# A change to a kernel

A Trainium2 kernel in Tile for eight cores. Each change is traced through the code before it is run; then its result is given, and at the end why.

## The inputs

From the reference program:

~~~python
D_MODEL = 1024
BATCH = 1
SEQ = 512
DEPTH = 1
GRID_W = 64
CTX_LEN = 256
N_HEADS = 8
QK_NOPE_DIM = 64
QK_ROPE_DIM = 32
V_HEAD_DIM = 64
Q_LORA_RANK = 384
KV_LORA_RANK = 256
ROPE_THETA = 10000.0
CONV_DIM = 512
CONV_WIDTH = 3
D_FF = 2816
Q_BLOCK = 128
EPS = 1e-6
ATTN_DIM = N_HEADS * V_HEAD_DIM
KV_END = KV_LORA_RANK
KR_END = KV_END + QK_ROPE_DIM
Q_END = KR_END + Q_LORA_RANK
CX_END = Q_END + CONV_DIM
CB_END = CX_END + CONV_DIM
CC_END = CB_END + CONV_DIM
GA_END = CC_END + D_MODEL
GC_END = GA_END + D_MODEL
IN_COLS = GC_END
kernel_name = 'hybrid_mla_shortconv_convffn_dit_block'
_drawn_inputs = setup_float32
def setup_float32(seed: int = 0) -> dict:
    key = jax.random.key(0)
    ks = jax.random.split(key, 24)
    L, D = DEPTH, D_MODEL
    def nrm(k, shape, fan_in, gain=1.0):
        return jax.random.normal(k, shape, jnp.float32) * (gain * fan_in ** -0.5)
    def norm_gain(k, shape):
        return 1.0 + 0.05 * jax.random.normal(k, shape, jnp.float32)
    def bias(k, shape):
        return 0.02 * jax.random.normal(k, shape, jnp.float32)
    return {
        'x': jax.random.normal(ks[0], (BATCH, SEQ, D), jnp.float32),
        'c': jax.random.normal(ks[1], (BATCH, D), jnp.float32),
        'ctx': jax.random.normal(ks[2], (BATCH, CTX_LEN, D), jnp.float32),
        'c_ctx': jax.random.normal(ks[3], (D,), jnp.float32),
        'w_ada': nrm(ks[4], (L, D, 6 * D), D, 0.5),
        'b_ada': bias(ks[5], (L, 6 * D)),
        'norm1_g': norm_gain(ks[6], (L, D)),
        'w_in': nrm(ks[7], (L, D, IN_COLS), D),
        'q_norm_g': norm_gain(ks[8], (L, Q_LORA_RANK)),
        'kv_norm_g': norm_gain(ks[9], (L, KV_LORA_RANK)),
        'w_uq': nrm(ks[10], (L, Q_LORA_RANK, N_HEADS * (QK_NOPE_DIM + QK_ROPE_DIM)), Q_LORA_RANK),
        'w_ukv': nrm(ks[11], (L, KV_LORA_RANK, N_HEADS * (QK_NOPE_DIM + V_HEAD_DIM)), KV_LORA_RANK),
        'conv_w': nrm(ks[12], (L, CONV_WIDTH, CONV_DIM), CONV_WIDTH),
        'conv_b': bias(ks[13], (L, CONV_DIM)),
        'w_attn_out': nrm(ks[14], (L, ATTN_DIM, D), ATTN_DIM),
        'w_conv_out': nrm(ks[15], (L, CONV_DIM, D), CONV_DIM),
        'w_o': nrm(ks[16], (L, D, D), D),
        'norm2_g': norm_gain(ks[17], (L, D)),
        'w_up': nrm(ks[18], (L, D, 2 * D_FF), D),
        'ffn_conv_w': nrm(ks[19], (L, CONV_WIDTH, 2 * D_FF), CONV_WIDTH),
        'ffn_conv_b': bias(ks[20], (L, 2 * D_FF)),
        'w_down': nrm(ks[21], (L, D_FF, D), D_FF),
        'final_g': norm_gain(ks[22], (D,)),
    }
def setup_float32(seed=0):
    import zlib
    import numpy as np
    out = dict(_drawn_inputs(seed))
    spreads = {}
    factors = {'ctx': 8.0,
     'c_ctx': 4.159,
     'norm1_g': 3.045,
     'q_norm_g': 8.0,
     'kv_norm_g': 8.0,
     'w_uq': 4.16,
     'conv_b': 26.147,
     'norm2_g': 3.579,
     'ffn_conv_b': 8.0}
    for name, (base, spread) in spreads.items():
        noise = np.random.default_rng([zlib.crc32(name.encode()), seed]).standard_normal(out[name].shape)
        drawn = base * np.exp(spread * noise) if base else spread * noise
        out[name] = __import__('jax').numpy.asarray(drawn.astype(out[name].dtype))
    for name, factor in factors.items():
        out[name] = (out[name] * factor).astype(out[name].dtype)
    return out
def setup_inputs():
    return {k: jnp.asarray(v).astype(jnp.bfloat16) for k, v in setup_float32(0).items()}
~~~

## The kernel

This version passes the check below. Lines that stand in the diff are not repeated here, as marked.

~~~python
import contextlib
import numpy as np
import ml_dtypes
from concourse import bass, mybir
AF = mybir.ActivationFunctionType
ALU = mybir.AluOpType
AX = mybir.AxisListType
BF = mybir.dt.bfloat16
F32 = mybir.dt.float32
R8 = ("core_a", "core_b", "hbm")
GROUPS = [list(range(8))]
EPS = 1e-6
def input_shard_spec():
    return {
        "w_ada": (None, R8, None),
        "c": (None, R8),
        "c_ctx": (R8,),
        "ctx": (None, R8, None),
        "conv_w": (None, None, R8),
        "conv_b": (None, R8),
        "w_down": (None, R8, None),
    }
def rope_tables():
    t = np.arange(512)
    inv = 10000.0 ** (-np.arange(0, 16, 2, dtype=np.float64) / 16)
    ang = np.stack([(t // 64)[:, None] * inv, (t % 64)[:, None] * inv], axis=1)
    cos = np.repeat(np.cos(ang)[:, :, None, :], 2, axis=2).reshape(512, 32)
    sin = np.sin(ang)
    sgn = np.stack([-sin, sin], axis=2).reshape(512, 32)
    tab = np.zeros((8, 128, 160))
    for r in range(8):
        own = slice(64 * r, 64 * r + 64)
        tab[r, 0:64, 0:64] = 1.0
        tab[r, 64:96, 0:64] = cos[own].T
        tab[r, 96:128, 0:64] = sgn[own].T
        tab[r, :, 0:64] *= 96 ** -0.5
        tab[r, 0:32, 64:128] = cos[own].T
        tab[r, 32:64, 64:128] = sgn[own].T
        tab[r, 0:32, 128:160] = 1.0
    dup = np.zeros((64, 128))
    for i in range(64):
        dup[i, 64 + i % 32] = 1.0
        dup[i, 96 + i % 32] = 1.0
    return tab.reshape(1024, 160), dup
def kernel(tc, ins, outs):
    nc = tc.nc
    out = outs[0]
    pid = nc.partition_id()
    tab_np, dup_np = rope_tables()
    tab_d = nc.inline_tensor(tab_np.astype(np.float32), name="ropetab")
    dup_d = nc.inline_tensor(dup_np.astype(np.float32), name="krdup")
    id_d = nc.inline_tensor(np.eye(128).astype(ml_dtypes.bfloat16), name="ident")
    V, S, T, G = nc.vector, nc.scalar, nc.tensor, nc.gpsimd
    def after(a, b):
        tc.add_manual_dep(a.ins, b.ins.name,
                          mybir.DependencyInfo(mybir.DependencyClass.Sync, mybir.DependencyReason.DATA),
                          reason="order of issue")
    def exchange(*parts):
        dsts = [p[0] for p in parts]
        with tc.collective(replica_groups=GROUPS, shared_outs=dsts, sems=len(parts)) as cc:
            incs = [cc.remote_dma_broadcast_einops(d, s, remote_sem=cc.sems[i], **{form: pat})
                    for i, (d, s, form, pat) in enumerate(parts)]
            for i, d in enumerate(dsts):
                cc.wait_inc(cc.sems[i], incs[i], acquire=[d])
    with tc.manual_schedule(engines={mybir.EngineType.SP, mybir.EngineType.PE, mybir.EngineType.DVE, mybir.EngineType.Activation, mybir.EngineType.Pool}), tc.sbuf_pool(name="sb", bufs=1) as sb, \
            contextlib.ExitStack() as stack:
        pools = [stack.enter_context(tc.tile_pool(name="ps", bufs=1, space=bass.MemoryType.PSUM)), 4]
        def big(name, rows=128):
            return pools[0].tile([rows, 1024], F32, name=name, tag="big", bufs=2)
        def bank(name, dt=F32):
            return pools[0].tile([128, 512 if dt == F32 else 1024], dt, name=name, tag="bank", bufs=pools[1])
        def st(shape, name, dt=BF, **kw):
            return sb.tile(shape, dt, name=name, **kw)
        xr = st([96, 1024], "xr")
        ada = st([128, 6144], "ada", tag="ada")
        ccol = st([128, 2], "ccol")
        ident = st([128, 128], "ident_sb")
        prm = st([80, 128], "prm")
        wmk = st([128, 8, 320], "wmk")
        wmq = st([128, 8, 384], "wmq")
        loc = st([128, 160], "loc", F32)
        dup = st([64, 128], "dup", F32)
        wuq = st([128, 3, 768], "wuq", tag="rcv0")
        wukv = st([128, 2, 1024], "wukv", tag="rcv1")
        wc = st([128, 8, 3, 64], "wc")
        wg = st([128, 8, 2, 128], "wg")
        cw = st([8, 352], "cw")
        cw2 = st([4, 64], "cw2")
        wao = st([128, 4, 1024], "wao")
        wco = st([128, 4, 1024], "wco")
        wo = st([128, 8, 1024], "wo")
        wup = st([128, 8, 704], "wup", tag="fall1")
        wdn = st([128, 3, 1024], "wdn")
        w_in = ins["w_in"][0].rearrange("(k p) f -> p k f", p=128)
# ... lines 95 to 108 stand in the diff
        sy(out=prm[75:77], in_=ins["kv_norm_g"].rearrange("o (t f) -> (o t) f", f=128))
        sy(out=prm[56:64], in_=ins["norm2_g"].rearrange("o (t f) -> (o t) f", f=128))
        sy(out=prm[64:72], in_=ins["final_g"].rearrange("(t f) -> t f", f=128))
        dmy = st([1, 8], "dmy", F32)
        def table(i, func):
            S.activation(dmy[:, i:i + 1], epst[0:1], func)
        ones = st([128, 128], "ones")
        epst = st([128, 1], "epst", F32)
        zer = st([128, 512], "zer")
        pr = st([64, 514], "pr")
        V.memset(zer[:], 0.0)
        V.memset(ones[:], 1.0)
        V.memset(epst[:], EPS)
        V.memset(pr[:, 0:1], 0.0)
        V.memset(pr[:, 513:514], 0.0)
        wcount = [0]
        def warm(n):
            wcount[0] += 1
            b = bank(f"warm{wcount[0]}")
            for i in range(n):
                T.matmul(b[:], zer[:, 0:128], zer[:], start=True, stop=True)
        warm(9)
        ch = st([128, 2], "ch", F32)
        ce = st([128, 2], "ce", F32)
        scf = st([128, 2], "scf", F32)
        schl = st([128, 2, 2], "schl")
        V.tensor_scalar(ch[:], ccol[:], -1.0, 80.0, ALU.mult, ALU.min)
        S.activation(ce[:], ch[:], AF.Exp)
        table(0, AF.Sqrt)
        V.tensor_scalar(ce[:], ce[:], 1.0, None, ALU.add)
        V.reciprocal(ce[:], ce[:])
        V.tensor_tensor(scf[:], ce[:], ccol[:], ALU.mult)
        V.tensor_copy(schl[:, 0], scf[:])
        V.tensor_tensor(schl[:, 1], scf[:], schl[:, 0], ALU.subtract)
        def mod_part(name, t0, n, nv):
            mp = bank("mp_" + name)
            for t in range(n):
                for j in range(nv):
                    T.matmul(mp[:, nv * t:nv * t + nv], ada[:, (t0 + t) * 128:(t0 + t + 1) * 128], schl[:, j, 0:nv], start=(j == 0), stop=(j == nv - 1))
            part = st([128, nv * n], "part_" + name, F32)
            allp = st([128, 8, nv * n], "allp_" + name, F32)
            red = st([128, n, nv], "red_" + name, F32)
            trig = V.tensor_copy(part[:], mp[:, 0:nv * n])
# ... lines 152 to 162 stand in the diff
        fb = ins["ffn_conv_b"]
        for j in range(2):
            sy(out=cw[4 * j:4 * j + 3], in_=fw[:, bass.ds(pid * 352 + 2816 * j, 352)])
            sy(out=cw[4 * j + 3:4 * j + 4], in_=fb[:, bass.ds(pid * 352 + 2816 * j, 352)])
        junk = st([96, 1024], "junk")
        rsx = st([96, 1], "rsx", F32)
        dgh = st([96, 2, 96], "dgh")
        S.activation(junk[:], xr[:], AF.Square, scale=1.0 / 32, accum_out=rsx[:])
        S.activation(rsx[:], rsx[:], AF.Sqrt, bias=epst[0:96])
        V.reciprocal(rsx[:], rsx[:])
        V.tensor_scalar(dgh[:, 0], ident[0:96, 0:96], rsx[:], None, ALU.mult)
        V.scalar_tensor_tensor(dgh[:, 1], ident[0:96, 0:96], rsx[:], dgh[:, 0], ALU.mult, ALU.subtract)
        warm(2)
        xo = bank("xo", BF)
        xoT = st([128, 8, 64], "xoT")
# ... lines 178 to 190 stand in the diff
        V.tensor_copy(pc[:, 0:77], pt[:, 0:77])
        for h in range(2):
            G.tensor_copy(wmk[:, :, 288:320].rearrange("p k (a h j) -> p k a h j", a=2, h=2)[:, :, :, h],
                          wmk[:, :, 256:288].rearrange("p k (a h j) -> p k a h j", a=2, h=2)[:, :, :, 1 - h])
        reduce_a()
        modu = st([128, 2, 8, 2], "modu", F32)
        V.tensor_tensor(modu[:].rearrange("p c t v -> p (c t) v"), red[:],
                        pc[:, 0:16].unsqueeze(2).broadcast_to([128, 16, 2]), ALU.add)
# ... lines 199 to 217 stand in the diff
        regions = [(lk, wmk, 0, 128, 0, 96), (lk, wmk, 128, 128, 96, 96), (lk, wmk, 256, 64, 192, 96),
                   (lq, wmq, 0, 128, 0, 64), (lq, wmq, 128, 128, 64, 64), (lq, wmq, 256, 128, 128, 64)]
        for lp, w, c0, m, o0, n in regions:
            for k in range(8):
                T.matmul(lp[0:m, o0:o0 + n], w[:, k, c0:c0 + m], hl[:, k, 0:n], start=(k == 0), stop=(k == 7))
        sqk = st([128, 192], "sqk")
        sqq = st([128, 192], "sqq")
        krt = st([64, 96], "krt", F32)
        chi = st([128, 384], "chi")
        clo = st([128, 384], "clo")
        def hilo(lp, i0, n, g, o0):
            V.tensor_scalar(chi[:, o0:o0 + n], lp[:, i0:i0 + n], pc[:, g:g + 1], None, ALU.mult)
            V.scalar_tensor_tensor(clo[:, o0:o0 + n], lp[:, i0:i0 + n], pc[:, g:g + 1], chi[:, o0:o0 + n], ALU.mult, ALU.subtract)
        S.activation(sqk[:], lk[:, 0:192], AF.Square, scale=1.0 / 16)
        V.tensor_tensor(krt[:], lk[0:64, 192:288], loc[0:64, 64:160], ALU.mult)
        hilo(lk, 0, 96, 75, 0)
        hilo(lk, 96, 96, 76, 96)
        S.activation(sqq[:], lq[:, 0:192], AF.Square, scale=384 ** -0.5)
        for k in range(3):
            hilo(lq, 64 * k, 64, 72 + k, 192 + 64 * k)
        sp = bank("sp")
        sp2 = bank("sp2")
        for k in range(2):
            T.matmul(sp[:, 0:96], ones[:], sqk[:, 96 * k:96 * k + 96], start=(k == 0), stop=(k == 1))
        for k in range(2):
            T.matmul(sp[0:96, 96:97], sqk[:, 96 * k:96 * k + 96], ones[:, 0:1], start=(k == 0), stop=(k == 1))
        krp = bank("krp")
        T.matmul(krp[:, 0:96], dup[:], krt[:], start=True, stop=True)
        for k in range(3):
            T.matmul(sp2[:, 0:64], ones[:], sqq[:, 64 * k:64 * k + 64], start=(k == 0), stop=(k == 2))
        rsb = st([128, 160], "rsb", F32)
        rst = st([96, 1], "rst", F32)
        krs = st([128, 96], "krs")
        S.activation(rsb[:, 0:96], sp[:, 0:96], AF.Sqrt, bias=epst[:])
# ... lines 252 to 270 stand in the diff
            i = 0
            for cs in (chi, clo):
                for k in range(2):
                    T.matmul(kp[0:64, c0:c0 + 96], wukv[:, k, h * 128:h * 128 + 64], cs[:, 96 * k:96 * k + 96], start=(i == 0), stop=(i == 3))
                    i += 1
        kl = st([64, 8, 96], "kl")
        for j in range(2):
            V.tensor_tensor(kl[:, 4 * j:4 * j + 4, :], kp[0:64, 512 * j:512 * j + 384].rearrange("p (h t) -> p h t", t=96),
                            rsb[0:64, 0:96].unsqueeze(1).broadcast_to([64, 4, 96]), ALU.mult)
        vp = bank("vp")
        for k in range(2):
            T.matmul(vp[0:96, :].rearrange("p (h d) -> p h d", d=64), chi[:, 96 * k:96 * k + 96],
# ... lines 283 to 288 stand in the diff
            for cs in (chi, clo):
                for k in range(3):
                    T.matmul(qp[:, h * 64:h * 64 + 64], wuq2[:, k, h, :], cs[:, 192 + 64 * k:256 + 64 * k], start=(i == 0), stop=(i == 5))
                    i += 1
        ql = st([128, 8, 64], "ql")
        mq = V.tensor_tensor(ql[:], qp[:].rearrange("p (h t) -> p h t", t=64), tq[:].unsqueeze(1).broadcast_to([128, 8, 64]), ALU.mult)
        KT = st([128, 8, 96], "KT")
        qT = st([128, 8, 64], "qT")
        vv = st([96, 8, 64], "vv")
        exchange((KT[0:64], kl[:], "rearrange", "R p S t -> S p R t"),
                 (KT[64:128], krs[64:128, :], "repeat", "R p t -> S p R t"),
                 (vv[:], vl[:], "rearrange", "R p S t -> S p R t"),
                 (qT[:], ql[:], "rearrange", "R p S t -> S p R t"))
        dly = st([128, 512], "dly", F32)
        dl = S.copy(dly[:], ql[:].rearrange("p h t -> p (h t)"))
        chain = []
        wao_d = ins["w_attn_out"][0].rearrange("(k p) f -> p k f", p=128)
        wco_d = ins["w_conv_out"][0].rearrange("(k p) f -> p k f", p=128)
        wo_d = ins["w_o"][0].rearrange("(k p) f -> p k f", p=128)
# ... lines 308 to 322 stand in the diff
        h2 = hall[:].rearrange("p k r t -> p k (r t)")
        sbg = st([64, 512], "sbg")
        sx = st([64, 512], "sx")
        gt = st([128, 2, 512], "gt")
        zT = st([64, 8, 64], "zT")
        zall = st([128, 8, 64], "zall")
        gall = st([128, 8, 2, 64], "gall")
        def proj(name, w, m):
            p = bank(name)
# ... lines 332 to 383 stand in the diff
            if half == 0:
                gps[j] = bank(f"gp{j}")
            for k in range(4 * half, 4 * half + 4):
# ... lines 387 to 432 stand in the diff
        g1h = st([128, 8], "g1h", F32)
        V.tensor_scalar(g1h[:], modl[:, 0:8], 0.5, None, ALU.mult)
# ... lines 435 to 450 stand in the diff
            for m in range(4 * j, 4 * j + 4):
                for k in range(4):
                    T.matmul(ya[j][:, (m % 4) * 64:(m % 4) * 64 + 64], wao[:, k, m * 128:(m + 1) * 128], oall[:, 2 * k, :], start=(k == 0), stop=(k == 3))
            sl = slice(4 * j, 4 * j + 4)
            V.scalar_tensor_tensor(t1[:, 4 * j:4 * j + 4], g16[:, 4 * j:4 * j + 4], 1.0,
                                   ya[j][:, 0:256].rearrange("p (m t) -> p m t", t=64), ALU.add, ALU.mult)
            V.tensor_tensor(t1[:, sl], t1[:, sl], t2[:, sl], ALU.add)
        warm(3)
        x1T = st([128, 8, 64], "x1T", F32)
        sq1 = st([128, 8, 64], "sq1")
        xa = st([128, 8, 64], "xa", F32)
        wp = [bank("wp0"), bank("wp1")]
        for j in range(2):
            for m in range(4 * j, 4 * j + 4):
                for k in range(8):
                    T.matmul(wp[j][:, (m % 4) * 64:(m % 4) * 64 + 64], wo[:, k, m * 128:(m + 1) * 128], t1[:, k, :], start=(k == 0), stop=(k == 7))
            sl = slice(4 * j, 4 * j + 4)
            V.tensor_tensor(x1T[:, sl], wp[j][:, 0:256].rearrange("p (m t) -> p m t", t=64), g1h[:, sl].unsqueeze(2).broadcast_to([128, 4, 64]), ALU.mult)
            V.tensor_tensor(x1T[:, sl], x1T[:, sl], xoT[:, sl], ALU.add)
            S.activation(sq1[:, sl], x1T[:, sl], AF.Square, scale=1.0 / 32)
            V.tensor_tensor(xa[:, sl], x1T[:, sl], a2[:, sl].unsqueeze(2).broadcast_to([128, 4, 64]), ALU.mult)
        ssp = bank("ssp")
        for k in range(8):
            T.matmul(ssp[:, 0:64], ones[:], sq1[:, k, :], start=(k == 0), stop=(k == 7))
        warm(12)
        rs2 = st([128, 64], "rs2", F32)
        S.activation(rs2[:], ssp[:, 0:64], AF.Sqrt, bias=epst[:])
        table(4, AF.Silu)
        V.reciprocal(rs2[:], rs2[:])
        hf = st([128, 8, 64], "hf")
        hfa = [st([128, 4, 8, 64], f"hfa{j}") for j in range(2)]
        for j in range(2):
            sl = slice(4 * j, 4 * j + 4)
            V.tensor_tensor(xa[:, sl], xa[:, sl], rs2[:].unsqueeze(1).broadcast_to([128, 4, 64]), ALU.mult)
            V.tensor_tensor(hf[:, sl], xa[:, sl], modl[:, 8 + 4 * j:12 + 4 * j].unsqueeze(2).broadcast_to([128, 4, 64]), ALU.add)
        exchange(*[(hfa[j][:], hf[:, 4 * j:4 * j + 4], "repeat", "R p k t -> S p k R t") for j in range(2)])
        stack.close()
        pools[:] = [stack.enter_context(tc.tile_pool(name="ps2", bufs=1, space=bass.MemoryType.PSUM)), 8]
        act = st([128, 3, 512], "act")
        ups = {}
        def up_part(i, j, kh):
            w, c0 = widths[i], cols[i + 3 * j]
            if kh == 0:
                ups[i, j] = bank(f"up{i}_{j}")
# ... lines 495 to 528 stand in the diff
            for k in ks:
                w = widths[k]
                T.matmul(dps[c][:], wdn[0:w, k, c * 128:(c + 1) * 128], act[0:w, k, :], start=(k == 0), stop=(k == 2))
        up_part(0, 1, 0)
# ... lines 533 to 559 stand in the diff
            if c % 2:
# ... lines 561 to 578 stand in the diff
            T.matmul(nsp[0:64, 0:1], sq2[:, c, :], ones[:, 0:1], start=(c == 0), stop=(c == 7))
        rs3 = st([64, 1], "rs3", F32)
        S.activation(rs3[:], nsp[0:64, 0:1], AF.Sqrt, bias=epst[0:64])
        V.reciprocal(rs3[:], rs3[:])
        ot = bank("ot", BF)
        for c in range(8):
            T.transpose(ot[0:64, c * 128:(c + 1) * 128], x2b[:, c, :], ident[:])
        fin = st([64, 1024], "fin")
        V.tensor_scalar(fin[:, 0:512], ot[0:64, 0:512], rs3[:], None, ALU.mult)
        S.activation(fin[:, 512:1024], ot[0:64, 512:1024], AF.Copy, scale=rs3[:])
        fall = [st([64, 8, 512], f"fall{j}", tag=f"fall{j}") for j in range(2)]
        exchange(*[(fall[j][:], fin[:, 512 * j:512 * j + 512], "repeat", "R p f -> S p R f") for j in range(2)])
        for j in range(2):
            sy(out=out[0].rearrange("(r p) f -> p r f", p=64)[:, :, 512 * j:512 * j + 512], in_=fall[j][:])
~~~

## The check

Each version is built for the chip and then run in the instruction-level simulator with its race detector on. The run must end, and the outputs must be finite and agree with the reference within bounds. A version can fail by a data race, a semaphore race, a deadlock, NaN or inf, wrong values, a read of memory that it has not written, or a refusal by the build. The simulator fills memory that was never written with NaN and refuses most reads of bytes that still belong to an earlier tile. Tile gives a tile its slot at its first write; tiles of one tag take their slots in the order in which the code first writes them, while other ready work may be reordered; a deadlock over slots is found when the kernel is built.

## Change 1, to the kernel above

~~~diff
--- before.py
+++ after.py
@@ -95,14 +95,13 @@
         w_up = ins["w_up"][0].rearrange("(k p) f -> p k f", p=128)
         x = ins["x"][0]
         sy = nc.sync.dma_start
-        sy(out=ccol[:, 0:1], in_=ins["c"][:].rearrange("o p -> p o"))
-        sy(out=ccol[:, 1:2], in_=ins["c_ctx"][:].unsqueeze(1))
-        for j in range(2):
-            sy(out=ada[:, 1024 * j:1024 * j + 1024], in_=ins["w_ada"][0][:, 1024 * j:1024 * j + 1024])
+        G.dma_start(out=ccol[:, 0:1], in_=ins["c"][:].rearrange("o p -> p o"))
+        G.dma_start(out=ccol[:, 1:2], in_=ins["c_ctx"][:].unsqueeze(1))
+        sy(out=ada[:, 0:1024], in_=ins["w_ada"][0][:, 0:1024])
         sy(out=xr[0:64], in_=x[bass.ds(pid * 64, 64), :])
         sy(out=xr[64:96], in_=ins["ctx"][0])
+        sy(out=ada[:, 1024:2048], in_=ins["w_ada"][0][:, 1024:2048])
         sy(out=ident[:], in_=id_d[:])
-        sy(out=wmk[:, :, 0:288], in_=w_in[:, :, 0:288])
         sy(out=prm[0:48], in_=ins["b_ada"].rearrange("o (t f) -> (o t) f", f=128))
         sy(out=prm[48:56], in_=ins["norm1_g"].rearrange("o (t f) -> (o t) f", f=128))
         sy(out=prm[72:75], in_=ins["q_norm_g"].rearrange("o (t f) -> (o t) f", f=128))
@@ -152,11 +151,12 @@
             exchange((allp[:], part[:], "repeat", "R p f -> S p R f"))
             return lambda: V.tensor_reduce(red[:].rearrange("p t v -> p (t v)"), allp[:].rearrange("p r f -> p f r"), AX.X, ALU.add), red, trig
         reduce_a, red, mod_a = mod_part("a", 0, 16, 2)
-        first = sy(out=wmq[:], in_=w_in[:, :, 288:672])
-        after(first, mod_a)
+        after(sy(out=wmk[:, :, 0:288], in_=w_in[:, :, 0:288]), mod_a)
+        sy(out=wmq[:], in_=w_in[:, :, 288:672])
         sy(out=wukv[:], in_=ins["w_ukv"][0].rearrange("(k p) f -> p k f", p=128))
         sy(out=loc[:], in_=tab_d[bass.ds(pid * 128, 128), :])
         sy(out=dup[:], in_=dup_d[:])
+        sy(out=wuq[:], in_=ins["w_uq"][0].rearrange("(k p) f -> p k f", p=128))
         sy(out=cw2[0:3], in_=ins["conv_w"][0])
         sy(out=cw2[3:4], in_=ins["conv_b"][:])
         fw = ins["ffn_conv_w"][0]
@@ -178,13 +178,14 @@
         for k in range(8):
             T.transpose(xo[:, k * 64:(k + 1) * 64], xr[0:64, k * 128:(k + 1) * 128], ident[0:64, 0:64])
         ptx = big("ptx")
-        xnT = st([128, 8, 96], "xnT", F32)
         for k in range(8):
             c0 = 512 * (k // 4) + 96 * (k % 4)
             for j in range(2):
                 T.matmul(ptx[:, c0:c0 + 96], xr[:, k * 128:(k + 1) * 128], dgh[:, j], start=(j == 0), stop=(j == 1))
-        for j in range(2):
-            S.copy(xnT[:, 4 * j:4 * j + 4].rearrange("p k t -> p (k t)"), ptx[:, 512 * j:512 * j + 384])
+        px = [ptx[:, 512 * j:512 * j + 384].rearrange("p (k t) -> p k t", t=96) for j in range(2)]
+        xcT = st([128, 8, 32], "xcT", F32)
+        for j in range(2):
+            S.copy(xcT[:, 4 * j:4 * j + 4], px[j][:, :, 64:96])
         pc = st([128, 80], "pc", F32)
         pt = bank("pt_prm", BF)
         T.transpose(pt[:, 0:77], prm[0:77, :], ident[0:77, 0:77])
@@ -199,19 +200,21 @@
         a1 = st([128, 8, 2], "a1", F32)
         V.scalar_tensor_tensor(a1[:], modu[:, 1], 1.0, pc[:, 48:56].unsqueeze(2).broadcast_to([128, 8, 2]), ALU.add, ALU.mult)
         hl = st([128, 8, 96], "hl")
+        xnT = st([128, 8, 64], "xnT", F32)
         hct = st([128, 8, 32], "hct", F32)
         for j in range(2):
             sl = slice(4 * j, 4 * j + 4)
-            V.tensor_tensor(xnT[:, sl, 0:64], xnT[:, sl, 0:64], a1[:, sl, 0:1].broadcast_to([128, 4, 64]), ALU.mult)
-            G.tensor_tensor(hct[:, sl], xnT[:, sl, 64:96], a1[:, sl, 1:2].broadcast_to([128, 4, 32]), ALU.mult)
-            mh = V.tensor_tensor(hl[:, sl, 0:64], xnT[:, sl, 0:64], modu[:, 0, sl, 0:1].broadcast_to([128, 4, 64]), ALU.add)
+            V.tensor_tensor(xnT[:, sl], px[j][:, :, 0:64], a1[:, sl, 0:1].broadcast_to([128, 4, 64]), ALU.mult)
+            G.tensor_tensor(hct[:, sl], xcT[:, sl], a1[:, sl, 1:2].broadcast_to([128, 4, 32]), ALU.mult)
+            mh = V.tensor_tensor(hl[:, sl, 0:64], xnT[:, sl], modu[:, 0, sl, 0:1].broadcast_to([128, 4, 64]), ALU.add)
             G.tensor_tensor(hl[:, sl, 64:96], hct[:, sl], modu[:, 0, sl, 1:2].broadcast_to([128, 4, 32]), ALU.add)
         hall = st([128, 8, 8, 64], "hall", tag="fall0")
         exchange((hall[:], hl[:, :, 0:64], "repeat", "R p k t -> S p k R t"))
         V.tensor_copy(xoT[:].rearrange("p k t -> p (k t)"), xo[:, 0:512])
-        after(sy(out=wuq[:], in_=ins["w_uq"][0].rearrange("(k p) f -> p k f", p=128)), mh)
         for j in range(3):
-            sy(out=wc[:, :, j, :], in_=w_in[:, :, bass.ds(pid * 64 + 672 + 512 * j, 64)])
+            l = sy(out=wc[:, :, j, :], in_=w_in[:, :, bass.ds(pid * 64 + 672 + 512 * j, 64)])
+            if j == 0:
+                after(l, mh)
         sy(out=wg[:], in_=w_in[:, :, bass.ds(pid * 256 + 2208, 256)].rearrange("p k (c f) -> p k c f", c=2))
         warm(3)
         lk, lq = bank("lk"), bank("lq")
@@ -252,19 +255,19 @@
         S.activation(rst[:], sp[0:96, 96:97], AF.Sqrt, bias=epst[0:96])
         S.copy(krs[64:128, :], krp[64:128, 0:96])
         S.activation(rsb[:, 96:160], sp2[:, 0:64], AF.Sqrt, bias=epst[:])
-        table(1, AF.Tanh)
-        V.reciprocal(rst[:], rst[:])
-        V.reciprocal(rsb[:, 0:96], rsb[:, 0:96])
-        V.reciprocal(rsb[:, 96:160], rsb[:, 96:160])
+        onesf = st([128, 96], "onesf", F32)
+        G.memset(onesf[:], 1.0)
         tq = st([128, 64], "tq", F32)
-        V.tensor_tensor(tq[:], loc[:, 0:64], rsb[:, 96:160], ALU.mult)
+        G.tensor_tensor(rsb[:, 0:96], onesf[:], rsb[:, 0:96], ALU.divide)
+        G.tensor_tensor(rst[:], onesf[0:96, 0:1], rst[:], ALU.divide)
         wuq2 = st([128, 3, 8, 128], "wuq2")
         wq4 = wuq[:].rearrange("p k (n d) -> p k n d", d=96)
         for k in range(3):
-            (S.copy if k == 1 else V.tensor_copy)(wuq2[:, k, :, 0:96], wq4[:, k])
+            (V.tensor_copy if k == 1 else S.copy)(wuq2[:, k, :, 0:96], wq4[:, k])
             for h in range(2):
                 G.tensor_copy(wuq2[:, k, :, 96:128].rearrange("p n (a h j) -> p n a h j", a=2, h=2)[:, :, :, h],
                               wq4[:, k, :, 64:96].rearrange("p n (a h j) -> p n a h j", a=2, h=2)[:, :, :, 1 - h])
+        G.tensor_tensor(tq[:], loc[:, 0:64], rsb[:, 96:160], ALU.divide)
         kp = big("kp")
         for h in range(8):
             c0 = 512 * (h // 4) + 96 * (h % 4)
@@ -283,6 +286,7 @@
                      wukv[:, k, :].rearrange("p (h d) -> p h d", d=128)[:, :, 64:128], start=(k == 0), stop=(k == 1))
         vl = st([96, 8, 64], "vl")
         S.activation(vl[:].rearrange("p h d -> p (h d)"), vp[0:96, :], AF.Copy, scale=rst[:])
+        table(1, AF.Tanh)
         qp = bank("qp")
         for h in range(8):
             i = 0
@@ -308,15 +312,11 @@
         def loads(w, d, n):
             for j in range(0, w.shape[1], n):
                 chain.append(sy(out=w[:, j:j + n], in_=d[:, j:j + n]))
-        loads(wco, wco_d, 2)
-        for j in range(2):
-            chain.append(sy(out=ada[:, 2048 + 2048 * j:4096 + 2048 * j], in_=ins["w_ada"][0][:, 2048 + 2048 * j:4096 + 2048 * j]))
-        loads(wo, wo_d, 2)
-        loads(wao, wao_d, 2)
-        for j in range(2):
-            chain.append(sy(out=wup[:, :, 352 * j:352 * j + 352], in_=w_up[:, :, bass.ds(pid * 352 + 2816 * j, 352)]))
-        chain.append(sy(out=wdn[:, 0:2, :], in_=ins["w_down"][0][0:256].rearrange("(k p) f -> p k f", p=128)))
-        chain.append(sy(out=wdn[0:96, 2, :], in_=ins["w_down"][0][256:352]))
+        loads(wco, wco_d, 1)
+        for j in range(2, 6):
+            chain.append(sy(out=ada[:, 1024 * j:1024 * j + 1024], in_=ins["w_ada"][0][:, 1024 * j:1024 * j + 1024]))
+        loads(wo, wo_d, 1)
+        loads(wao, wao_d, 1)
         after(chain[0], dl)
         for i in range(3, len(chain)):
             after(chain[i], chain[i - 3])
@@ -332,52 +332,55 @@
             for k in range(8):
                 T.matmul(p[0:m, :], w[:, k], h2[:, k, :], start=(k == 0), stop=(k == 7))
             return p
-        pw2 = bank("pw2", BF)
-        T.transpose(pw2[0:64, 0:4], cw2[:], ident[0:4, 0:4])
-        w2c = st([64, 4], "w2c", F32)
-        V.tensor_copy(w2c[:], pw2[0:64, 0:4])
-        d2 = st([64, 3, 64], "d2")
-        for k in range(3):
-            V.tensor_scalar(d2[:, k, :], ident[0:64, 0:64], w2c[:, k:k + 1], None, ALU.mult)
-        cp = proj("cp", wc[:, :, 2, :], 64)
-        S.copy(sx[:], cp[0:64, :])
         widths = (128, 128, 96, 128, 128, 96)
         cols = (0, 128, 256, 352, 480, 608)
         pw = bank("pw", BF)
+        T.transpose(pw[0:64, 32:36], cw2[:], ident[0:4, 0:4])
+        for j in range(3):
+            T.transpose(pw[0:widths[j], j * 8:j * 8 + 8], cw[:, cols[j]:cols[j] + widths[j]], ident[0:8, 0:8])
+        w2c = st([64, 4], "w2c", F32)
+        V.tensor_copy(w2c[:], pw[0:64, 32:36])
+        d2 = st([64, 3, 64], "d2")
         fc = st([128, 3, 8], "fc", F32)
-        for j in range(3):
-            w = widths[j]
-            T.transpose(pw[0:w, j * 8:j * 8 + 8], cw[:, cols[j]:cols[j] + w], ident[0:8, 0:8])
-            V.tensor_copy(fc[0:w, j, :], pw[0:w, j * 8:j * 8 + 8])
-        dtap = st([128, 3, 3, 128], "dtap")
-        for j in range(3):
-            for k in range(3):
-                G.tensor_scalar(dtap[0:widths[j], j, k, :], ident[0:widths[j], :], fc[0:widths[j], j, k:k + 1], None, ALU.mult)
+        for k in range(3):
+            V.tensor_scalar(d2[:, k, :], ident[0:64, 0:64], w2c[:, k:k + 1], None, ALU.mult)
+            V.tensor_copy(fc[0:widths[k], k, :], pw[0:widths[k], k * 8:k * 8 + 8])
+        cp = proj("cp", wc[:, :, 2, :], 64)
+        S.copy(sx[:], cp[0:64, :])
+        dtap = st([96, 3, 128], "dtap")
+        for k in range(3):
+            G.tensor_scalar(dtap[:, k, :], ident[0:96, :], fc[0:96, 2, k:k + 1], None, ALU.mult)
         K2 = KT[:].rearrange("p r t -> p (r t)")
         Q2 = qT[:].rearrange("p r t -> p (r t)")
         nmx = st([128, 4], "nmx", F32)
         sm = st([128, 4], "sm", F32)
         rsm = st([128, 4], "rsm", F32)
         oT = st([64, 8, 64], "oT")
-        Ps = {}
+        Ps, ss, PTs = {}, {}, {}
         def scores(t):
             s = big(f"s{t}")
             for n0, n1 in ((0, 512), (512, 768)):
                 T.matmul(s[:, n0:n1], Q2[:, t * 128:(t + 1) * 128], K2[:, n0:n1], start=True, stop=True)
+            ss[t] = s
+        def soft(t):
+            s = ss[t]
             V.reduce_max(nmx[:, t:t + 1], s[:, 0:768], AX.X, negate=True)
             Ps[t] = st([128, 768], "P", tag="P", bufs=3)
             S.activation(Ps[t][:], s[:, 0:768], AF.Exp, bias=nmx[:, t:t + 1], accum_out=sm[:, t:t + 1])
-        def xproj():
-            xp = bank("xp")
-            for k in range(8):
-                T.matmul(xp[:], wc[:, k, 0:2, :].rearrange("p j f -> p (j f)"), h2[:, k, :], start=(k == 0), stop=(k == 7))
-            V.tensor_tensor(pr[:, 1:513], xp[0:64, :], sx[:], ALU.mult)
-            S.copy(sbg[:], xp[64:128, :])
+        def xproj(half):
+            if half == 0:
+                gps["x"] = bank("xp")
+            for k in range(4 * half, 4 * half + 4):
+                T.matmul(gps["x"][:], wc[:, k, 0:2, :].rearrange("p j f -> p (j f)"), h2[:, k, :], start=(k == 0), stop=(k == 7))
+        def zmul():
+            V.tensor_tensor(pr[:, 1:513], gps["x"][0:64, :], sx[:], ALU.mult)
+            S.copy(sbg[:], gps["x"][64:128, :])
         def zconv():
-            zp = bank("zp")
+            gps["z"] = bank("zp")
             for k in range(3):
-                T.matmul(zp[0:64, :], d2[:, k, :], pr[:, k:k + 512], start=(k == 0), stop=(k == 2))
-            V.scalar_tensor_tensor(zT[:].rearrange("p s t -> p (s t)"), zp[0:64, :], w2c[:, 3:4], sbg[:], ALU.add, ALU.mult)
+                T.matmul(gps["z"][0:64, :], d2[:, k, :], pr[:, k:k + 512], start=(k == 0), stop=(k == 2))
+        def zout():
+            V.scalar_tensor_tensor(zT[:].rearrange("p s t -> p (s t)"), gps["z"][0:64, :], w2c[:, 3:4], sbg[:], ALU.add, ALU.mult)
             exchange((zall[0:64], zT[:], "rearrange", "R p S t -> S p R t"))
         gps = {}
         def gate(j, half):
@@ -387,46 +390,77 @@
                 T.matmul(gps[j][:], wg[:, k, j, :], h2[:, k, :], start=(k == 0), stop=(k == 7))
             if half:
                 S.activation(gt[:, j, :], gps[j][:], AF.Tanh, scale=0.5)
+        def diag(t):
+            V.reciprocal(rsm[:, t:t + 1], sm[:, t:t + 1])
+            dgs[t] = st([128, 128], "dg", tag="dg", bufs=2)
+            V.tensor_scalar(dgs[t][:], ident[:], rsm[:, t:t + 1], None, ALU.mult)
         def flip(t):
-            P = Ps[t]
-            V.reciprocal(rsm[:, t:t + 1], sm[:, t:t + 1])
-            dg = st([128, 128], "dg", tag="dg", bufs=2)
-            V.tensor_scalar(dg[:], ident[:], rsm[:, t:t + 1], None, ALU.mult)
-            PT = st([96, 8, 128], "PT", tag="PT", bufs=2)
+            PTs[t] = st([96, 8, 128], "PT", tag="PT", bufs=2)
             for j in range(2):
-                pj = bank(f"p{j}_{t}")
+                pjs[t, j] = bank(f"p{j}_{t}")
                 for k in range(4):
-                    T.matmul(pj[0:96, k * 128:(k + 1) * 128], P[:, (4 * j + k) * 96:(4 * j + k + 1) * 96], dg[:], start=True, stop=True)
-                (S.copy if j else V.tensor_copy)(PT[:, 4 * j:4 * j + 4].rearrange("p k q -> p (k q)"), pj[0:96, :])
-            return PT
-        def values(t, PT):
-            op = bank(f"op{t}")
+                    T.matmul(pjs[t, j][0:96, k * 128:(k + 1) * 128], Ps[t][:, (4 * j + k) * 96:(4 * j + k + 1) * 96], dgs[t][:], start=True, stop=True)
+        def take(t):
+            for j in range(2):
+                (S.copy if j else V.tensor_copy)(PTs[t][:, 4 * j:4 * j + 4].rearrange("p k q -> p (k q)"), pjs[t, j][0:96, :])
+        def values(t):
+            ops[t] = bank(f"op{t}")
             for k in range(8):
-                T.matmul(op[0:64, 0:128], vv[:, k, :], PT[:, k, :], start=(k == 0), stop=(k == 7))
-            V.tensor_copy(oT[:, 2 * t:2 * t + 2].rearrange("p s t -> p (s t)"), op[0:64, 0:128])
+                T.matmul(ops[t][0:64, 0:128], vv[:, k, :], PTs[t][:, k, :], start=(k == 0), stop=(k == 7))
+        def put(t):
+            return V.tensor_copy(oT[:, 2 * t:2 * t + 2].rearrange("p s t -> p (s t)"), ops[t][0:64, 0:128])
+        dgs, pjs, ops = {}, {}, {}
         scores(0)
         scores(1)
-        xproj()
-        PT = flip(0)
+        soft(0)
+        soft(1)
+        xproj(0)
+        xproj(1)
+        diag(0)
+        flip(0)
+        take(0)
+        zmul()
         scores(2)
+        diag(1)
+        gate(0, 0)
+        values(0)
+        flip(1)
+        soft(2)
+        take(1)
+        put(0)
+        scores(3)
         zconv()
-        values(0, PT)
-        gate(0, 0)
-        PT = flip(1)
-        scores(3)
+        diag(2)
         gate(0, 1)
-        values(1, PT)
+        values(1)
+        flip(2)
+        soft(3)
+        take(2)
+        put(1)
+        zout()
         gate(1, 0)
-        PT = flip(2)
+        diag(3)
+        values(2)
+        flip(3)
+        take(3)
+        put(2)
+        reduce_b, red2, _ = mod_part("b", 16, 32, 1)
         gate(1, 1)
-        exchange((gall[:], gt[:], "rearrange", "R p c (S t) -> S p R c t"))
-        values(2, PT)
-        reduce_b, red2, _ = mod_part("b", 16, 32, 1)
-        PT = flip(3)
-        values(3, PT)
+        values(3)
+        lo = put(3)
         oall = st([128, 8, 64], "oall")
-        exchange((oall[0:64], oT[:], "rearrange", "R p S t -> S p R t"))
+        exchange((oall[0:64], oT[:], "rearrange", "R p S t -> S p R t"),
+                 (gall[:], gt[:], "rearrange", "R p c (S t) -> S p R c t"))
         table(2, AF.Sqrt)
+        chain = []
+        for j in range(2):
+            chain.append(sy(out=wup[:, :, 352 * j:352 * j + 352], in_=w_up[:, :, bass.ds(pid * 352 + 2816 * j, 352)]))
+        chain.append(sy(out=wdn[:, 0:2, :], in_=ins["w_down"][0][0:256].rearrange("(k p) f -> p k f", p=128)))
+        chain.append(sy(out=wdn[0:96, 2, :], in_=ins["w_down"][0][256:352]))
+        after(chain[0], lo)
+        def paired(a):
+            return a[:].rearrange("p (r two) t -> p r two t", two=2)
+        V.tensor_copy(paired(zall)[64:128, :, 0], paired(zall)[0:64, :, 1])
         reduce_b()
         modl = st([128, 32], "modl", F32)
         V.tensor_tensor(modl[:], red2[:, :, 0], pc[:, 16:48], ALU.add)
@@ -435,16 +469,13 @@
         a2 = st([128, 8], "a2", F32)
         V.scalar_tensor_tensor(a2[:], modl[:, 16:24], 1.0, pc[:, 56:64], ALU.add, ALU.mult)
         g16 = gall[:].rearrange("p r c t -> p (r c) t")
-        def paired(a):
-            return a[:].rearrange("p (r two) t -> p r two t", two=2)
-        V.tensor_copy(paired(zall)[64:128, :, 0], paired(zall)[0:64, :, 1])
         yc = bank("yc")
         for m in range(8):
             for k in range(4):
                 T.matmul(yc[:, m * 64:m * 64 + 64], wco[:, k, m * 128:(m + 1) * 128], zall[:, 2 * k, :], start=(k == 0), stop=(k == 3))
         t2 = st([128, 8, 64], "t2")
         V.scalar_tensor_tensor(t2[:], g16[:, 8:16], 1.0, yc[:].rearrange("p (m t) -> p m t", t=64), ALU.add, ALU.mult)
-        V.tensor_copy(paired(oall)[64:128, :, 0], paired(oall)[0:64, :, 1])
+        S.copy(paired(oall)[64:128, :, 0], paired(oall)[0:64, :, 1])
         ya = [bank("ya0"), bank("ya1")]
         t1 = st([128, 8, 64], "t1")
         for j in range(2):
@@ -495,34 +526,33 @@
             for k in range(4):
                 T.matmul(ups[i, j][0:w, :], wup[:, 4 * kh + k, c0:c0 + w],
                          hfa[kh][:, k].rearrange("p r t -> p (r t)"), start=(kh == 0 and k == 0), stop=(kh == 1 and k == 3))
-        upads = [st([128, 514], f"upad{i}") for i in range(3)]
-        for i in range(3):
-            V.memset(upads[i][:, 0:1], 0.0)
-            V.memset(upads[i][:, 513:514], 0.0)
+        upad = st([96, 514], "upad")
+        V.memset(upad[:, 0:1], 0.0)
+        V.memset(upad[:, 513:514], 0.0)
         cvs = {}
-        def conv_val(i):
+        def conv(i, j):
+            w, f0 = widths[i], 4 * j
+            u = ups[i, j]
+            cv = st([128, 512], "cv", F32, tag="cv", bufs=2)
+            cvs[i, j] = st([128, 512], "cvb", tag=f"cvb{j}", bufs=2)
+            S.activation(cv[0:w, :], u[0:w, :], AF.Identity, scale=fc[0:w, i, f0 + 1:f0 + 2], bias=fc[0:w, i, f0 + 3:f0 + 4])
+            V.scalar_tensor_tensor(cv[0:w, 1:512], u[0:w, 0:511], fc[0:w, i, f0:f0 + 1], cv[0:w, 1:512], ALU.mult, ALU.add)
+            V.tensor_copy(cvs[i, j][0:w, 511:512], cv[0:w, 511:512])
+            V.scalar_tensor_tensor(cvs[i, j][0:w, 0:511], u[0:w, 1:512], fc[0:w, i, f0 + 2:f0 + 3], cv[0:w, 0:511], ALU.mult, ALU.add)
+        def finish(i):
             w = widths[i]
-            u = ups[i, 1]
-            cv = st([128, 512], "cv", F32, tag="cv", bufs=2)
-            cvs[i] = st([128, 512], "cvb", tag="cvb", bufs=2)
-            S.activation(cv[0:w, :], u[0:w, :], AF.Identity, scale=fc[0:w, i, 5:6], bias=fc[0:w, i, 7:8])
-            V.scalar_tensor_tensor(cv[0:w, 1:512], u[0:w, 0:511], fc[0:w, i, 4:5], cv[0:w, 1:512], ALU.mult, ALU.add)
-            V.tensor_copy(cvs[i][0:w, 511:512], cv[0:w, 511:512])
-            V.scalar_tensor_tensor(cvs[i][0:w, 0:511], u[0:w, 1:512], fc[0:w, i, 6:7], cv[0:w, 0:511], ALU.mult, ALU.add)
-        def gate_u(i):
-            w = widths[i]
-            S.copy(upads[i][0:w, 1:513], ups[i, 0][0:w, :])
-        def gate_conv(i):
-            w = widths[i]
-            gc = bank(f"gc{i}")
-            for k in range(3):
-                T.matmul(gc[0:w, :], dtap[0:w, i, k, 0:w], upads[i][0:w, k:k + 512], start=(k == 0), stop=(k == 2))
             gs = st([128, 512], "gs", tag="gs", bufs=2)
-            S.activation(gs[0:w, :], gc[0:w, :], AF.Silu, bias=fc[0:w, i, 3:4])
-            V.tensor_tensor(act[0:w, i, :], cvs[i][0:w, :], gs[0:w, :], ALU.mult)
+            if i < 2:
+                S.activation(gs[0:w, :], cvs[i, 0][0:w, :], AF.Silu)
+            else:
+                gc = bank("gc")
+                for k in range(3):
+                    T.matmul(gc[0:w, :], dtap[0:w, k, 0:w], upad[0:w, k:k + 512], start=(k == 0), stop=(k == 2))
+                S.activation(gs[0:w, :], gc[0:w, :], AF.Silu, bias=fc[0:w, i, 3:4])
+            V.tensor_tensor(act[0:w, i, :], cvs[i, 1][0:w, :], gs[0:w, :], ALU.mult)
         dps = {}
         part = st([128, 8, 512], "dpart", tag="ada")
-        rv = [st([128, 8, 4, 64], f"rcv{hh}", tag=f"rcv{hh}") for hh in range(2)]
+        rv = [st([128, 8, 2, 64], f"rcv{q}") for q in range(4)]
         def down(c, ks):
             if c not in dps:
                 dps[c] = bank(f"dp{c}")
@@ -533,27 +563,26 @@
         up_part(0, 0, 0)
         up_part(1, 1, 0)
         up_part(0, 1, 1)
-        conv_val(0)
+        conv(0, 1)
         up_part(0, 0, 1)
-        gate_u(0)
+        conv(0, 0)
+        finish(0)
         up_part(1, 1, 1)
-        conv_val(1)
-        gate_conv(0)
+        conv(1, 1)
         for kh in range(2):
             up_part(1, 0, kh)
-        gate_u(1)
+        conv(1, 0)
+        finish(1)
         for kh in range(2):
             up_part(2, 1, kh)
-        conv_val(2)
-        gate_conv(1)
+        conv(2, 1)
         for kh in range(2):
             up_part(2, 0, kh)
-        gate_u(2)
-        for c in range(4):
+        S.copy(upad[:, 1:513], ups[2, 0][0:96, :])
+        for c in range(2):
             down(c, (0, 1))
-        gate_conv(2)
-        table(5, AF.Sqrt)
-        for c in range(4, 7):
+        finish(2)
+        for c in range(2, 7):
             down(c, (0, 1))
         for c in range(8):
             down(c, (2,) if c < 7 else (0, 1, 2))
@@ -561,18 +590,21 @@
                 S.activation(part[:, c, :], dps[c][:], AF.Copy, scale=modl[:, 24 + c:25 + c])
             else:
                 V.tensor_scalar(part[:, c, :], dps[c][:], modl[:, 24 + c:25 + c], None, ALU.mult)
-        exchange(*[(rv[hh][:], part[:, 4 * hh:4 * hh + 4], "rearrange", "R p c (S t) -> S p R c t") for hh in range(2)])
-        warm(6)
+        table(5, AF.Sqrt)
+        exchange(*[(rv[q][:], part[:, 2 * q:2 * q + 2], "rearrange", "R p c (S t) -> S p R c t") for q in range(4)])
+        warm(5)
         x2 = st([128, 8, 64], "x2", F32)
         x2b = st([128, 8, 64], "x2b")
         sq2 = st([128, 8, 64], "sq2")
         nsp = bank("nsp")
+        fps = [bank("fp0"), bank("fp1")]
         for hh in range(2):
-            fp = bank(f"fp{hh}")
-            for r in range(8):
-                T.matmul(fp[:, 0:256], ident[:], rv[hh][:, r].rearrange("p c t -> p (c t)"), start=(r == 0), stop=(r == 7))
+            for q in (2 * hh, 2 * hh + 1):
+                o0 = 128 * (q % 2)
+                for r in range(8):
+                    T.matmul(fps[hh][:, o0:o0 + 128], ident[:], rv[q][:, r].rearrange("p c t -> p (c t)"), start=(r == 0), stop=(r == 7))
             xs = x2[:, hh * 4:hh * 4 + 4, :]
-            V.tensor_tensor(xs.rearrange("p c t -> p (c t)"), fp[:, 0:256], x1T[:, hh * 4:hh * 4 + 4, :].rearrange("p c t -> p (c t)"), ALU.add)
+            V.tensor_tensor(xs.rearrange("p c t -> p (c t)"), fps[hh][:, 0:256], x1T[:, hh * 4:hh * 4 + 4, :].rearrange("p c t -> p (c t)"), ALU.add)
             S.activation(sq2[:, hh * 4:hh * 4 + 4, :], xs, AF.Square, scale=1.0 / 32)
             V.tensor_tensor(x2b[:, hh * 4:hh * 4 + 4, :], xs, pc[:, 64 + hh * 4:68 + hh * 4].unsqueeze(2).broadcast_to([128, 4, 64]), ALU.mult)
         for c in range(8):
~~~

### Trace

1. Hunks in order.
 - Loads: `ccol` moves to the Pool queue, the two `ada` a-half loads now have the `xr` loads between them, and the `wmk` load moves down.
 - `wmk` is tied to `mod_a`, and `wuq` loads earlier.
 - `xnT` is no longer copied whole from `ptx`. Only context columns go to `xcT`, so `px` keeps two `big` banks live longer.
 - The modulation reads `px` and `xcT`. `after(l, mh)` moves to the first `wc` load.
 - Reciprocals become Pool divides by way of `onesf`. `table(1)` moves after `vl`.
 - Chain loads are cut finer; `wup` and `wdn` leave the chain.
 - Attention is split into stages (tags `bank`, `big`, `P`, `PT`, `dg`). `pw2` merges into `pw`, and `dtap` shrinks.
 - `gall` joins the `oall` exchange, and the `zall` copy moves up.
 - The `oall` copy goes to ScalarE.
 - FFN: `conv`, `finish`, one `upad`, tags `cvb0` and `cvb1`.
 - `rv` becomes four tiles with four semaphores, and `fps` holds two column groups per bank.

2. Loads. `ada` columns 0:1024 and 1024:2048 are both written before `mod_part("a", 0, 16, 2)`, which reads 0:2048. SP stops at the `wmk` load until `mod_a`, a VectorE copy of `mp`. That copy needs `ada` (earlier on SP) and `ccol` (now Pool), so nothing it needs lies behind SP's stop. The Pool copy `wmk[:, :, 288:320]` from 256:288 stands later in the code than the load of 0:288. The `wuq` load follows `mod_a` on SP and precedes the loads that wait on `mh`, so the copies into `wuq2` find it written.

3. Does `ptx` held longer starve the tag `big`? Two slots serve `ptx`, `kp`, s0, s1, s2, s3. `kp` takes the second slot. s0 needs `ptx` free: its last readers are `V.tensor_tensor(xnT[:, sl], px[j][:, :, 0:64], ...)`, emitted before `lk`. s1 needs `kp` free, which the `kl` multiply gives. s2 needs `soft(0)` and s3 needs `soft(1)`; both are emitted before `scores(2)` and `scores(3)`. The tag flows.

4. Operands of that part. `px[j]` is [128,4,96] over a 384-column piece inside one bank; 0:64 goes to VectorE with `a1` in SBUF, so there is one PSUM input. The Trainium skill's PSUM page lets VectorE take at most one and bars GpSimd altogether; `hct` reads `xcT` in SBUF, which both `S.copy` trips fill (k 0:4, 4:8). `xnT` is now [128,8,64], and each slice `sl` of it is written before the `hl` add that reads it.

5. Divides. `onesf` is memset over [128,96] before use. `rsb[:, 0:96]` and `rst` are divided in place on Pool, and both were written by the Sqrt activations above. `tq = loc / rsb[:, 96:160]` equals the old multiply by a reciprocal. Is anything left reading 96:160 as a reciprocal? In the printed lines only `tq` does. All operands are SBUF fp32. The Trainium skill does not say whether GpSimd takes `divide`; that remains a small doubt. `vl` uses `rst` after the divide, and `kl` uses `rsb[0:64, 0:96]` after it. ScalarE's `table(1, AF.Tanh)` only writes `dmy`.

6. `pw`: transposes land at columns 0:8, 8:16, 16:24 and 32:36. All start on a 4-byte boundary with even counts, so the pairwise writes described for PE transposes fall on their own elements. `fc` for k=2 is written on rows 0:96, which `dtap[:, k, :]` and `fc[0:96, 2, ...]` match.

7. Banks in the attention part, four slots, each engine in code order.
 - `pw` and `cp` are read (V copies, `sx`) before xp. Then xp, p0_0, p1_0 hold three.
 - gp0 is the fourth. op0 needs a release: `take(0)` and `zmul` are emitted earlier, and they wait only on PE work already issued. Then p0_1 and p1_1 use the slots freed by xp and the p tiles.
 - zp comes after `take(1)` and `put(0)`. These follow `soft(2)`, which needs `scores(2)`, earlier on PE. Live: gp0, zp.
 - op1, p0_2, p1_2: the last may need gp0's slot. `gate(0, 1)` precedes `values(1)` on PE, and its Tanh stands on ScalarE before `soft(3)`, so the slot returns.
 - gp1 comes after `take(2)`, `put(1)`, `zout`. Then op2, p0_3, p1_3 make four; mp_b needs `take(3)` or `put(2)`, both emitted earlier. op3 fits beside gp1 and mp_b.
 No PE instruction waits on a reader that follows it.

8. Other rings. `P` with 3 slots: the fourth tile needs `flip(0)` done, which precedes `soft(3)`. `PT` with 2: PTs[2] needs `values(0)`, earlier. `dg` with 2: dgs[2] needs `flip(0)`, earlier. `diag(t)` follows `soft(t)`, so `sm` is written. The dictionaries `gps`, `dgs`, `pjs`, `ops` are bound before the first call.

9. Does PE stall for ever at `mod_part("b")`? It needs `ada` 2048:6144. `for j in range(2, 6)` writes exactly 2048, 3072, 4096 and 5120 onward. Those SP loads precede the new `wup` loads, and only `wup` waits on `lo`, which is `put(3)`. SP's order therefore holds no cycle.

10. Exchanges. `gt` is finished by `gate(1, 1)` and `oT` by `put(3)`, both before the joint exchange. The `zall` copy stands after `zout`'s exchange, whose acquire names `zall`; `yc` reads it afterwards. `S.copy` of `oall` 0:64 into 64:128 is a shift between partition starts, like the printed `S.copy(sbg[:], ...xp[64:128])`. Only even r slots are read, 2k, and their upper halves are filled.

11. FFN, eight banks. Six `ups` tiles, then dp0 and dp1 make eight. `gc` needs a release; up0_1 is released by `conv(0, 1)`. dp2 to dp6 with dp0, dp1 and `gc` make eight, all `ups` being read by `conv` or by the `upad` copy beforehand. dp7 can take the slot of `gc` or dp0. `down` for c=0,1 with k=0,1 needs act 0 and 1, from `finish(0)` and `finish(1)`.

12. Values of `conv(i, 0)`: f0=0, taps fc 0,1,2 and bias 3; for j=1, 4 to 7. Column 0 lacks the left tap and column 511 the right, the same as zero padding. `cvb` columns 0:511 and 511:512 are both written. Silu without a second bias is right for i<2; i=2 adds bias 3 after its matmul. `cv` (2 slots) has its third tile wait on VectorE work already emitted; cvs[2,1] waits on `finish(0)`.

13. `rv[q]` takes part 2q:2q+2. `fps[hh]` gets 0:128 complete, then 128:256 with `start` in the same bank. The Trainium skill's PSUM page says such a start clears bits, not data, and the first group has no later matmul. The order (c t) matches `x1T`. The name `rcv0`, whether or not it shares `wuq`'s slot, meets a long-finished reader. Space grows by about 3 KiB, offset in part by the removed `upads` and `dtap`.

14. Weighing: no certain fault emerged. The riskiest new access is p1_2 reusing gp0's slot, closed by `S.activation(gt[:, j, :], gps[j][:], AF.Tanh, scale=0.5)` in `gate(0, 1)` ahead of `flip(2)`. What doubt remains is the Pool `divide` and lines left out. The forecast is a pass.

Verdict before the run: it passes the check (chance of passing: 83 in 100).

### Result

The version was refused by the build.

~~~text
AssertionError: tensor_tensor on nc.gpsimd: divide with in0 dt.float32, in1 dt.float32 and out dt.float32 has no Pool-engine datapath: with a floating-point out the Pool engine runs only pow, or add, subtract and mult on floating-point inputs (neuron-cc: NCC_IBIR766 "the Pool engine only supports pow/add/subtract/mult for float TensorTensor", or NCC_IXCG966 / NCC_IXCG083 when in0 is a 32- or 64-bit integer); use nc.vector.tensor_tensor
~~~

## Trying a fix

The message says that a Pool `tensor_tensor` with a floating-point out runs only pow, add, subtract and mult; step 5 left this as a small doubt about `divide`. Change 1 puts three such divides on `G`: `rsb[:, 0:96]` and `rst[:]` divide `onesf` in place, and `tq[:]` divides `loc[:, 0:64]` by `rsb[:, 96:160]`. All operands are F32, so each of the three would be refused. The message does not tell which one it met first. A repair has to supply 1/sqrt in all three column groups without a Pool divide. `V.reciprocal` did this in the passing kernel, so it returns for `rst` and both parts of `rsb`. The `tq` operation stays on Pool as mult, which the message admits. `onesf` then has no reader and goes.

~~~diff
--- before.py
+++ after.py
@@ -256,9 +256,8 @@
         S.copy(krs[64:128, :], krp[64:128, 0:96])
         S.activation(rsb[:, 96:160], sp2[:, 0:64], AF.Sqrt, bias=epst[:])
-        onesf = st([128, 96], "onesf", F32)
-        G.memset(onesf[:], 1.0)
+        V.reciprocal(rst[:], rst[:])
+        V.reciprocal(rsb[:, 0:96], rsb[:, 0:96])
+        V.reciprocal(rsb[:, 96:160], rsb[:, 96:160])
         tq = st([128, 64], "tq", F32)
-        G.tensor_tensor(rsb[:, 0:96], onesf[:], rsb[:, 0:96], ALU.divide)
-        G.tensor_tensor(rst[:], onesf[0:96, 0:1], rst[:], ALU.divide)
         wuq2 = st([128, 3, 8, 128], "wuq2")
         wq4 = wuq[:].rearrange("p k (n d) -> p k n d", d=96)
@@ -268,5 +267,5 @@
                 G.tensor_copy(wuq2[:, k, :, 96:128].rearrange("p n (a h j) -> p n a h j", a=2, h=2)[:, :, :, h],
                               wq4[:, k, :, 64:96].rearrange("p n (a h j) -> p n a h j", a=2, h=2)[:, :, :, 1 - h])
-        G.tensor_tensor(tq[:], loc[:, 0:64], rsb[:, 96:160], ALU.divide)
+        G.tensor_tensor(tq[:], loc[:, 0:64], rsb[:, 96:160], ALU.mult)
         kp = big("kp")
         for h in range(8):
~~~

No printed Pool divide remains. The three reciprocals wait only for Sqrt activations emitted above them, and `tq`, `kl` and `vl` read finished reciprocals, so no cycle over engines arises. SBUF use falls by the 384 bytes per partition of `onesf`. The refusal came early in the build, so a slot deadlock in the staged attention, an SBUF overflow or a race may still be hidden; the traced bank counts speak for a pass. Chance of passing: 80 in 100.

The patched version passed the check.

The run confirms that the build takes the patched lines and that the check passes; it was not run on a chip. The patch cures the fault for the check. It gives up the reciprocals on Pool, which return to VectorE, while `tq` stays on Pool as a multiply. No printed line needs the same mend. The regrouped attention and FFN were tested only together with the rest, so no hunk is proven alone.

## Why change 1 failed

The deciding rule comes from the build's own list, as its message states it: an elementwise operation of two tensors is legal on Pool only if the operation itself is on the list for its dtypes. SBUF placement and matching shapes do not replace that test. Before the change the three reciprocals stood on VectorE and `tq` was a VectorE multiply, while the Pool `tensor_tensor` calls that are printed, on `hct` and `hl`, used only `ALU.mult` and `ALU.add`.

On a chip. The build refuses this version, so no program exists and nothing reaches a chip.

The trace in hindsight. Step 5 went wrong. It checked the dtype and memory of the divides, left the operation itself as a small doubt, and passed on; the op was not matched to the engine. The diff gave a warning: the printed Pool `tensor_tensor` calls of the passing kernel, on `hct` and `hl`, use only `ALU.mult` and `ALU.add`, and its reciprocals were on `V`. The printed code alone does not state the rule; knowledge of the builder's list does. Step 14 then weighed this doubt lightly and called a bank reuse the riskiest new access. Step 13 also miscounts the space, which has no part in the refusal. Per partition, `rv` adds 4096 bytes if `rcv0` and `rcv1` share the old slots and 8192 if they do not, the second `cvb` tag adds 2048 and `onesf` 384, while `upads` and `dtap` give back 3592. The figure of about 3 KiB fits only as the net sum with shared slots, not as a growth that is still to be offset.

Of the deciding steps, 2 (loads), 3 (the tag `big`) and 7 (banks) hold: the patched version keeps the lines that they trace, and it passes the check.

To carry over. When a change moves an elementwise operation to GpSimd, check the ALU op together with its dtypes: by this message a `tensor_tensor` there with a floating-point out may be pow, or add, subtract or mult on floating-point inputs, and `divide` is refused.
